# A change to a kernel

A Trainium2 kernel in raw Bass. Each change is traced through the code before it is run; then its result is given, and at the end why.

## The inputs

From the reference program:

~~~python
D_MODEL = 1024
BATCH = 1
SEQ = 512
DEPTH = 2
N_MIXERS = 3
N_A = len(range(0, DEPTH, N_MIXERS))
N_B = len(range(1, DEPTH, N_MIXERS))
N_C = len(range(2, DEPTH, N_MIXERS))
N_SUBLAYERS = 3
N_MOD = 3
CONV_WIDTH = 31
N_HEADS = 16
HEAD_DIM = D_MODEL // N_HEADS
Q_BLOCK = 128
POOL_WINDOWS = (2, 4, 8, 16)
POOL_GROUPS = len(POOL_WINDOWS)
POOL_GROUP_DIM = D_MODEL // POOL_GROUPS
D_FF = ((8 * D_MODEL // 3 + 127) // 128) * 128
EPS = 1e-6
kernel_name = "hybrid_conv_stickbreak_pool_macaron"
_drawn_inputs = setup_inputs
def setup_inputs(seed: int = 0) -> dict:
    key = jax.random.key(seed)
    ks = jax.random.split(key, 26)
    n = lambda k, shape, s: jax.random.normal(k, shape, jnp.float32) * s
    D, F, G = D_MODEL, D_FF, POOL_GROUP_DIM
    return {
        "x": n(ks[0], (BATCH, SEQ, D), 1.0),
        "c": n(ks[1], (BATCH, D), 1.0),
        "cond_w": n(ks[2], (D, D), D ** -0.5),
        "cond_b": n(ks[3], (D,), 0.02),
        "ada_w": n(ks[4], (DEPTH, D, N_SUBLAYERS * N_MOD * D), 0.1 * D ** -0.5),
        "ada_b": n(ks[5], (DEPTH, N_SUBLAYERS * N_MOD * D), 0.02),
        "norm_g": 1.0 + n(ks[6], (DEPTH, N_SUBLAYERS, D), 0.02),
        "ffn_w1": n(ks[7], (DEPTH, 2, D, F), D ** -0.5),
        "ffn_w3": n(ks[8], (DEPTH, 2, D, F), D ** -0.5),
        "ffn_w2": n(ks[9], (DEPTH, 2, F, D), F ** -0.5),
        "a_w_in": n(ks[10], (N_A, D, 2 * D), D ** -0.5),
        "a_b_in": n(ks[11], (N_A, 2 * D), 0.02),
        "a_dw": n(ks[12], (N_A, CONV_WIDTH, D), CONV_WIDTH ** -0.5),
        "a_dw_b": n(ks[13], (N_A, D), 0.02),
        "a_ln_g": 1.0 + n(ks[14], (N_A, D), 0.02),
        "a_ln_b": n(ks[15], (N_A, D), 0.02),
        "a_w_out": n(ks[16], (N_A, D, D), D ** -0.5),
        "a_b_out": n(ks[17], (N_A, D), 0.02),
        "b_w_qkv": n(ks[18], (N_B, D, 3 * D), D ** -0.5),
        "b_q_g": 1.0 + n(ks[19], (N_B, HEAD_DIM), 0.02),
        "b_k_g": 1.0 + n(ks[20], (N_B, HEAD_DIM), 0.02),
        "b_w_o": n(ks[21], (N_B, D, D), D ** -0.5),
        "p_w": n(ks[22], (N_C, POOL_GROUPS, G, G), G ** -0.5),
        "p_b": n(ks[23], (N_C, POOL_GROUPS, G), 0.02),
        "p_scale": 1.0 + n(ks[24], (N_C, D), 0.1),
    }
def setup_inputs(seed=0):
    import zlib
    import numpy as np
    out = dict(_drawn_inputs(seed))
    spreads = {}
    factors = {'cond_b': 8.0,
     'a_b_in': 4.394,
     'a_ln_g': 4.194,
     'a_ln_b': 4.71,
     'a_b_out': 2.816,
     'b_q_g': 8.0,
     'b_k_g': 22.63}
    for name, (base, spread) in spreads.items():
        noise = np.random.default_rng([zlib.crc32(name.encode()), seed]).standard_normal(out[name].shape)
        drawn = base * np.exp(spread * noise) if base else spread * noise
        out[name] = __import__('jax').numpy.asarray(drawn.astype(out[name].dtype))
    for name, factor in factors.items():
        out[name] = (out[name] * factor).astype(out[name].dtype)
    return out
~~~

## The kernel

This version passes the check below. Parts that the changes do not touch are left out, as marked.

~~~python
from contextlib import ExitStack
import numpy as np
import concourse.bass as bass
from concourse import mybir
F32 = mybir.dt.float32
F32R = mybir.dt.float32r
U32 = mybir.dt.uint32
ALU = mybir.AluOpType
ACT = mybir.ActivationFunctionType
P = 128
S = 512
D = 1024
F = 2816
KD = D // P
# ... lines 15 to 17 left out
PB = [5] * KD
TV = [W - 4 * b for b in PB]
# ... lines 20 to 29 left out
SLAB = KD * 2 * P
DOWN = HF * P
GW = 512
# ... lines 33 to 35 left out
N_UP = [0, 50, 88, 142]
N_DOWN = [n + KF for n in N_UP]
N_CONV = N_DOWN[0] + 2 * KD
N_OUT = N_CONV + KD
N_QKV = N_DOWN[2] + 2 * KD
N_WO = N_QKV + 12
assert N_UP[1] == N_OUT + 4 and N_UP[2] == N_DOWN[1] + 2 * KD and N_UP[3] == N_WO + 4
VEC = {}
_at = 0
for _name, _n in (("norm_g", 6 * KD), ("ada_b", 2 * 9 * KD), ("cond_b", KD), ("c", KD), ("b_in", 2 * KD),
                  ("dw_b", KD), ("ln_g", KD), ("ln_b", KD), ("b_out", KD), ("qk_g", 2)):
# ... lines 47 to 61 stand in the diff
        def sb(name, shape, dt=F32):
            return ctx.enter_context(nc.sbuf_tensor(name, shape, dt))
        def sem(name):
            return ctx.enter_context(nc.semaphore(name))
        x = sb("x", [P, KD, S])
        with nc.sbuf_tensor("stk0", [P, 6, S], F32R) as stk0:
            pass
        act_tmp = sb("act_tmp", [P, 2, S])
        with nc.sbuf_tensor("sq_tmp", [P, 2, S], F32) as sq_tmp:
            pass
        parts = sb("parts", [P, 2, S], F32R)
        ss = sb("ss", [P, S])
        ada_acc = sb("ada_acc", [P, GW])
        fac_hi, fac_lo = parts[:, 0, :], parts[:, 1, :]
        ident = sb("ident", [P, P])
        ones = sb("ones", [P, P])
# ... lines 78 to 81 left out
        e_pre = sb("e_pre", [P, KD])
        e_col = sb("e_col", [P, KD])
# ... lines 84 to 90 left out
        raw0 = sb("raw0", [P, SLAB])
        w0 = sb("w0", [P, 2, SLAB], F32R)
        raw = [raw0, None]
        wsp = [w0, None]
        with ExitStack() as scope:
            def ov(name, shape, dt=F32):
                return scope.enter_context(nc.sbuf_tensor(name, shape, dt))
            raw[1] = ov("raw1", [P, SLAB])
            wsp[1] = ov("w1", [P, 2, SLAB], F32R)
            ada_raw = ov("ada_raw", [P, 4, GW])
            g_hi = ov("g_hi", [P, KF, S], F32R)
            g_lo = ov("g_lo", [P, KF, S], F32R)
        with ExitStack() as scope:
            ov("pad_h", [P, 4 * SLAB + 2 * KF * S])
            h_hi = ov("h_hi", [P, KD, S], F32R)
# ... lines 106 to 112 stand in the diff
            u = ov("u", [P, 2, S + W - 1])
            v_odd = ov("v_odd", [P, S])
# ... lines 115 to 150 left out
        ps = ctx.enter_context(nc.psum_tensor("ps", [P, 8, S], F32))
        pair = [[ps[:, 0, :], ps[:, 1, :]], [ps[:, 2, :], ps[:, 3, :]]]
        down_ps = [ps[:, 4, :], ps[:, 5, :]]
        row = ps[:, 6, :]
        ada_ps = ps[:, 7, 0:8]
        ada_rows = ps[:, 7, 0:P].rearrange("p (n r) -> p n r", n=4)
        ada_t = ps[:, 7, P:2 * P]
        mean_row = ps[:, 7, :]
        pivot_row = ps[:, 6, :]
        ln_sq, ln_sum = ps[:, 4, 0:4], ps[:, 0, 0:4]
        pivot_ps = ps[:, 7, 0:4]
        pivot_col, off_sq = st[:, 24:28], st[:, 28:32]
# ... lines 163 to 169 stand in the diff
        con_s = sem("con_in")
        out_s = sem("out_written")
        ones_done = sem("ones_done")
        hi_done = sem("hi_done")
        lo_done = sem("lo_done")
# ... lines 175 to 181 stand in the diff
        e_done = sem("e_done")
        sq_done = sem("sq_done")
        ss_step = sem("ss_step")
# ... lines 185 to 194 left out
        gs_done = sem("gs_done")
# ... lines 196 to 204 left out
        shift_step = sem("shift_step")
        bias_sum = sem("bias_sum")
        bias_done = sem("bias_done")
        fac_kept = sem("fac_kept")
        u0_done = sem("u0_done")
        h_done = sem("h_done")
        h_odd_done = sem("h_odd_done")
# ... lines 212 to 260 left out
        def vcol(name, i, n=1):
            return vec[:, VEC[name] + i:VEC[name] + i + n]
        def mod(layer, sub, which, i=0, n=KD):
            at = ((layer * 3 + sub) * 3 + which) * KD + i
            return mods[:, at:at + n]
# ... lines 266 to 272 left out
        def restack(queue, c, groups):
# ... lines 274 to 277 left out
            for g in groups:
                for j in range(4):
                    at = TV[c] + PB[c] * j
                    queue.dma_start(u_blk[32 * j:32 * j + 32, c % 2, g, 0:n],
                                    u[32 * g:32 * g + 32, c % 2, at:at + n]).then_inc(ublk_s[c % 2], 16)
# ... lines 283 to 287 left out
            return 6 * m
        def entry(m):
# ... lines 290 to 295 stand in the diff
            return (sq_tmp if c % 4 >= 2 else act_tmp)[:, c % 2, :]
        @block.sync
        def _(sp):
            def load(n, src, cols=SLAB):
                if n >= 2:
                    sp.wait_ge(lo_done, n - 1)
                sp.dma_start(raw[n % 2][:, 0:cols], src).then_inc(raw_s[n % 2], 16)
# ... lines 303 to 311 left out
            def ffn_loads(j):
                nb = Q_BODIES[j]
# ... lines 314 to 323 left out
                for lo_i, hi_i in ((1, 7), (7, KD)) if j == 0 else ((1, KD),):
                    with sp.Fori(lo_i, hi_i) as i:
                        for s in range(2):
                            sp.wait_ge(lo_done, N_DOWN[j] + 2 * i - 1 + s)
                            sp.dma_start(raw[s][:, 0:DOWN], down_in[2 * KD * j + 2 * i + s, :, :]) \
                                .then_inc(raw_s[s], 16)
                        if hi_i == 7:
# ... lines 331 to 349 stand in the diff
            sp.wait_ge(x_done, KD)
            sp.dma_start(dw[:, :, :], dw_in).then_inc(dw_s, 16)
            sp.dma_start(dw_blk[:, :], dwb_in).then_inc(dw_s, 16)
            for c in range(KD):
                load(N_CONV + c + 2, mix_in[c + 2, :, :])
                restack(sp, c, (0, 1))
# ... lines 356 to 372 left out
            for c in range(KD):
                at, s_in = stk[c % 2], stk_s[c % 2]
# ... lines 375 to 399 left out
        def _(pool):
            pool.memset(eps_col, EPS).then_inc(ones_done, 1)
            pool.memset(ones[:, :], 1.0).then_inc(ones_done, 1)
            def squares(m, c):
                if c == 0 or c == KD - 1:
                    return
                pool.wait_ge(sq_done, KD * m + c + 1)
                if c > 1:
                    pool.wait_ge(ss_step, ss_steps(m) + c - 1)
                a = sq_tmp[:, 0, :] if c == 1 else ss[:, :]
                pool.tensor_tensor(ss[:, :], a, sq_tmp[:, c % 2, :], ALU.add).then_inc(ss_step, 1)
            def h_odds(m):
                for c in range(1, KD, 2):
# ... lines 413 to 420 stand in the diff
            h_odds(1)
            def v_add(c):
# ... lines 423 to 470 left out
        def _(act):
            def hi(n, cols=SLAB):
                act.wait_ge(raw_s[n % 2], 16 * (n // 2 + 1))
                if n >= 2:
                    act.wait_ge(slab_done, n - 1)
                act.activation(wsp[n % 2][:, 0, 0:cols], raw[n % 2][:, 0:cols], ACT.Copy).then_inc(hi_done, 1)
# ... lines 477 to 484 left out
            def root(m):
# ... lines 486 to 490 left out
                act.activation(st[:, 4:8], row[:, 0:4], ACT.Sqrt, bias=eps_col, scale=1.0 / D) \
                    .then_inc(sqrt_done, 1)
            def entry_high(m, c):
                if c == 0:
                    act.wait_ge(gs_done, (m if m < 2 else m - 1) + 1)
                act.activation(entry(m)[0][:, c, :], x[:, c, :], ACT.Copy, scale=gs[:, c:c + 1]).then_inc(ehi_done, 1)
# ... lines 497 to 503 stand in the diff
                            act.wait_ge(slab_done, FIRST[m] + 1)
                    shift = mod(layer, sub, 0, c, 1)
                    if c % 2:
                        act.activation(t_buf(c), t_buf(c), ACT.Identity, bias=shift).then_inc(hsum_done, 1)
                        act.wait_ge(hsum_done, h_odd_parts(m) + c // 2 + 1)
                        act.activation(h_hi[:, c, :], t_buf(c), ACT.Copy).then_inc(hhi_done, 1)
                    else:
                        act.activation(h_hi[:, c, :], t_buf(c), ACT.Identity, bias=shift).then_inc(hhi_done, 1)
# ... lines 512 to 521 stand in the diff
                    act.activation(tmp, pair[s][0], ACT.Silu).then_inc(silu_done, 1)
                act.wait_ge(g_full, KF * j + 2 * i + s + 1)
                act.activation(g_hi[:, 2 * i + s, :], tmp, ACT.Copy).then_inc(ghi_done, 1)
                if split:
                    act.wait_ge(raw_s[s], 16 * (N_UP[j] // 2 + 2) + 16 * i)
                    act.activation(wsp[s][:, 0, :], raw[s][:, :], ACT.Copy).then_inc(hi_done, 1)
            def ffn(j, m, nxt, last=False):
                nb = Q_BODIES[j]
# ... lines 530 to 539 left out
                for d in range(KD):
# ... lines 541 to 543 left out
                    elif not last:
                        hi(nxt)
                    if not last:
                        square(m, d, x[:, d, :], x_done, KD * max(0, m - 2) + d + 1)
                        entry_high(m, d)
                if not last:
                    hi(nxt + 1)
# ... lines 551 to 562 stand in the diff
            root(1)
            h_his(1, 0, 1)
            def distance(c):
                act.wait_ge(cen_done, c + 1)
# ... lines 567 to 574 stand in the diff
                    act.activation(act_tmp[:, c % 2, :], pair[c % 2][1], ACT.Sigmoid, bias=vcol("b_in", KD + c)) \
                        .then_inc(sig_done, 1)
                if c < KD - 1:
                    hi(N_CONV + c + 2)
# ... lines 579 to 680 left out
        def _(dve):
            def lo(n, cols=SLAB):
# ... lines 683 to 713 stand in the diff
            def factor(m):
                vv, sd, y0, y1 = st[:, 0:4], st[:, 4:8], st[:, 8:12], st[:, 16:20]
                if m == 2:
                    dve.wait_ge(stat_done, m + 1)
                    dve.wait_ge(off_step, 3)
                    dve.scalar_tensor_tensor(out=vv, in0=ln_sq, scalar=1.0 / D, in1=off_sq, op0=ALU.mult,
                                             op1=ALU.subtract).then_inc(vec_step, 1)
                    centre(2)
                    dve.wait_ge(sqrt_done, m + 1)
                else:
                    dve.wait_ge(sqrt_done, m + 1)
                    dve.tensor_scalar(vv, row[:, 0:4], 1.0 / D, EPS, ALU.mult, ALU.add).then_inc(vec_step, 1)
                dve.reciprocal(y0, sd).then_inc(vec_step, 1)
                dve.wait_ge(vec_step, 4 * m + 2)
                dve.tensor_tensor(y1, y0, y0, ALU.mult).then_inc(vec_step, 1)
                dve.wait_ge(vec_step, 4 * m + 3)
                dve.scalar_tensor_tensor(out=y1, in0=y1, scalar=-0.5, in1=vv, op0=ALU.mult, op1=ALU.mult) \
                    .then_inc(vec_step, 1)
                dve.wait_ge(vec_step, 4 * m + 4)
                dve.scalar_tensor_tensor(out=sd, in0=y1, scalar=1.5, in1=y0, op0=ALU.add, op1=ALU.mult) \
                    .then_inc(fac_step, 1)
                dve.wait_ge(fac_step, m + 1)
                dve.tensor_copy(st_r[:, :], sd).then_inc(facr_step, 1)
                for part in range(2):
                    if part == 1:
                        dve.tensor_tensor(y0, sd, f32(st_r[:, :]), ALU.subtract).then_inc(facr_step, 1)
                    dve.wait_ge(facr_step, 2 * m + part + 1)
                    dve.tensor_tensor(
                        (fac_hi, fac_lo)[part].rearrange("p (c m) -> p c m", c=4),
                        ident[:, :].rearrange("p (c m) -> p c m", c=1).broadcast_to((P, 4, P)),
# ... lines 744 to 750 stand in the diff
            def entry_low(m, c):
                dve.wait_ge(ehi_done, KD * ENTRY[m] + c + 1)
                e = entry(m)
                dve.scalar_tensor_tensor(out=e[1][:, c, :], in0=x[:, c, :], scalar=gs[:, c:c + 1],
# ... lines 755 to 763 stand in the diff
                        dve.wait_ge(shift_step, KD * ENTRY[m] + k)
                        dve.scalar_tensor_tensor(out=shift_acc, in0=src, scalar=w, in1=shift_acc, op0=ALU.mult,
                                                 op1=ALU.add).then_inc(shift_step, 1)
            def keep_bias(m):
                dve.wait_ge(bias_sum, ENTRY[m] + 1)
                if m == 1:
                    for b in range(2):
                        dve.tensor_tensor(b0[:, b:b + 1], bias_ps[:, b:b + 1], vcol("b_in", KD * b), ALU.add) \
                            .then_inc(bias_done, 1)
                    dve.drain().then_inc(bias_done, 1)
                else:
                    dve.tensor_copy(b0[:, :], bias_ps).then_inc(bias_done, 1)
            def first_factor(m, dst, src):
                if src is pair[0][0] or src is pair[0][1]:
                    dve.wait_ge(slab_done, FIRST[m] + 1)
# ... lines 779 to 793 stand in the diff
                        elif b >= 4:
                            dve.wait_ge(h_done, h_parts(m) + b // 2 - 1)
                        dve.scalar_tensor_tensor(out=t_buf(b), in0=x[:, b, :], scalar=gs[:, b:b + 1],
                                                 in1=row, op0=ALU.mult, op1=ALU.mult).then_inc(t_done, 1)
                    dve.wait_ge(hhi_done, KD * m + c + 1)
# ... lines 799 to 806 stand in the diff
                dve.wait_ge(gate_done, k)
            def x_add(d, src):
                dve.scalar_tensor_tensor(out=x[:, d, :], in0=src, scalar=gt[:, d:d + 1], in1=x[:, d, :],
                                         op0=ALU.mult, op1=ALU.add).then_inc(x_done, 1)
            def up_step(j, i, s, ada, split=True, take=True, first=None):
# ... lines 812 to 818 stand in the diff
                    dve.wait_ge(silu_done, f + 1)
                    dve.wait_ge(u0_done, 2 * ENTRY[first] + 2)
                    dve.scalar_tensor_tensor(out=tmp, in0=up_tmp[1], scalar=b0[:, 1:2], in1=tmp, op0=ALU.add,
                                             op1=ALU.mult).then_inc(g_full, 1)
                else:
                    dve.wait_ge(silu_done, f + 1)
                    dve.tensor_tensor(tmp, tmp, pair[s][1], ALU.mult).then_inc(g_full, 1)
                dve.wait_ge(ghi_done, f + 1)
                dve.tensor_tensor(g_lo[:, 2 * i + s, :], tmp, f32(g_hi[:, 2 * i + s, :]),
                                  ALU.subtract).then_inc(g_done, 1)
                if split:
                    dve.wait_ge(hi_done, n + 3)
                    dve.tensor_tensor(wsp[s][:, 1, :], raw[s][:, :], f32(wsp[s][:, 0, :]), ALU.subtract) \
                        .then_inc(lo_done, 1)
                else:
                    lo(N_DOWN[j] + s, DOWN)
                if ada:
                    q = Q_FFN[j] + i
                    if s == 0 and take:
                        ada_take(q - 1)
                    dve.wait_ge(ada_s, 16 * (2 * q - 11 + s))
# ... lines 840 to 851 stand in the diff
                            up_step(j, i, s, True)
                if nb < 10:
                    with dve.Fori(max(nb, 1), 10) as i:
                        for s in range(2):
                            up_step(j, i, s, False)
# ... lines 857 to 863 left out
                for d in range(KD):
# ... lines 865 to 876 left out
                    if j == 0 and 1 <= d <= 6:
# ... lines 878 to 881 left out
                        ada_half(q, s, ada_raw, ada_acc[:, :])
                if nb == 11:
                    ada_take(Q_FFN[j] + 10 if j else Q_DOWN + 2)
                if m:
                    entry_low(m, KD - 1)
# ... lines 887 to 908 stand in the diff
                b = slice(32 * j, 32 * j + 32)
                dve.tensor_copy(eye_blk[b, :], ident[b, b]).then_inc(eye_done, 1)
# ... lines 911 to 918 left out
            def taps(c, lo_t, hi_t):
                for t in range(lo_t, hi_t):
                    src = u[:, c % 2, t:t + S]
                    w = dw[:, c, t:t + 1]
                    dst = v[:, c, :] if t % 2 == 0 else v_odd[:, :]
# ... lines 924 to 936 left out
            def from_pivot(c):
                dve.wait_ge(pivot_done, 1)
                dve.wait_ge(v_done, c + 1)
                dve.scalar_tensor_tensor(out=prod[:, c, :], in0=pivot_row, scalar=-1.0 / (PIVOT * P), in1=v[:, c, :],
                                         op0=ALU.mult, op1=ALU.add).then_inc(cen_done, 1)
            first_factor(1, prod[:, 0, :], pair[0][1]).then_inc(u0_done, 1)
            first_factor(1, prod[:, 1, :], pair[0][0]).then_inc(u0_done, 1)
            for c in range(KD):
                dve.wait_ge(sig_done, c + 1)
                if c >= 2:
                    dve.wait_ge(ublk_s[c % 2], 256 * (c // 2))
# ... lines 948 to 954 stand in the diff
                dve.wait_ge(u_done, c + 1)
                taps(c, 0, 1)
                if c < KD - 1:
                    lo(N_CONV + c + 2)
# ... lines 959 to 1137 left out
        def _(pe):
# ... lines 1139 to 1142 left out
            def two_chunks(slot, banks, m=None, between=None, at_k=2):
                w = wsp[slot]
                for k in range(KD):
                    if k == at_k and between:
                        between()
                    at = [slice((2 * k + b) * P, (2 * k + b + 1) * P) for b in range(2)]
# ... lines 1149 to 1162 left out
                    for b in range(2):
                        last = pe.matmul(banks[b], w[:, 0, at[b]], h_lo[:, k, :], start=False, stop=(k == KD - 1),
                                         skip_group_check=True)
                return last
            def first_slab(m):
                hi_, lo_ = entry(m)
                w = wsp[0]
                if m in (3, 6):
                    pe.wait_ge(x_done, KD * (m - 2) + KD - 2)
# ... lines 1172 to 1180 stand in the diff
                        at = slice((2 * k + b) * P, (2 * k + b + 1) * P)
                        last = triple(pair[0][b], w[:, 0, at], w[:, 1, at], hi_[:, k, :], lo_[:, k, :],
                                      k == 0, k == KD - 1)
                    if k < KD - 1:
                        last.then_inc(e_used, 1)
                return last
            def bias_sums(m):
                pe.wait_ge(shift_step, KD * (ENTRY[m] + 1))
                if m in (1, 4):
                    pe.wait_ge(mod_done, (Q_DOWN + 2 if m == 1 else Q_FFN[1] + 10) + 1)
                for b in range(2):
                    last = pe.matmul(bias_ps[:, b:b + 1], shift_acc[:, b * P:(b + 1) * P], ones[:, 0:1], start=True,
                                     stop=True, skip_group_check=True)
                last.then_inc(bias_sum, 1)
            def two_chunks_in_turn(slot, banks):
                w = wsp[slot]
                for b in range(2):
                    for k in range(KD):
                        at = slice((2 * k + b) * P, (2 * k + b + 1) * P)
# ... lines 1200 to 1205 left out
            def sums(m):
                def add(src, first, sem_):
                    for c in range(4):
                        last = pe.matmul(row[:, c:c + 1], src[:, c * P:(c + 1) * P], ones[:, 0:1],
                                         start=(first and c == 0), stop=not first, skip_group_check=True)
                    if sem_ is not None:
                        last.then_inc(sem_, 1)
                pe.wait_ge(ss_step, ss_steps(m) + 6)
                add(ss, True, None)
                pe.wait_ge(sq_done, KD * m + KD)
                add(sq_tmp[:, 1, :], False, stat_done)
            def spread(m):
                pe.wait_ge(rdiag_done, 2 * m + 1)
                pe.matmul(row, ones_r[:, :], fac_hi, start=True, stop=False)
                pe.wait_ge(rdiag_done, 2 * m + 2)
                pe.matmul(row, ones_r[:, :], fac_lo, start=False, stop=True).then_inc(row_done, 1)
            def ada_reduce(q):
                pe.wait_ge(ada_step, 8 * q + (STEP0 - 40))
                for b in range(4):
                    last = pe.matmul(ada_rows[32 * b:32 * b + 32, :, :], ones[:, 0:32],
# ... lines 1226 to 1250 stand in the diff
                reduce_ = (lambda: ada_reduce(Q_FFN[j] + i - 1)) if ada and s == 1 else None
# ... lines 1252 to 1263 stand in the diff
                            up_step(j, i, s, None, True)
                if nb < 11:
                    with pe.Fori(nb + 1, 11) as i:
                        for s in range(2):
                            up_step(j, i, s, None, False)
                with pe.Fori(0, KD // 2) as i:
                    for s in range(2):
                        for half in range(2):
# ... lines 1272 to 1274 left out
                            for k in range(HF):
                                at = slice(k * P, (k + 1) * P)
# ... lines 1277 to 1279 left out
                            last.then_inc(slab_done, 1)
                    if j == 0:
                        ada_reduce(Q_DOWN - 1 + i)
                if j and nb == 11:
# ... lines 1284 to 1294 stand in the diff
                if c >= 2:
                    pe.wait_ge(u_done, c - 1)
                if c == 0:
                    first_slab(1).then_inc(slab_done, 1)
                    return
                two_chunks(c % 2, pair[c % 2], 1 if c == 1 else None, pivot if c == PIVOT + 1 else None, 4) \
                    .then_inc(slab_done, 1)
# ... lines 1302 to 1310 left out
            def conv_taps(c):
# ... lines 1312 to 1315 left out
                for t in range(PB[c]):
                    for g in range(4):
                        at = (g * PB[c] + t) * 32
                        last = pe.matmul(ps[32 * g:32 * g + 32, 4 + c % 2, :], taps_w[:, c % 2, at:at + 32],
                                         u_blk[:, c % 2, g, t:t + S], start=(t == 0), stop=(t == PB[c] - 1),
                                         skip_group_check=True)
# ... lines 1322 to 1363 left out
            for s in range(12):
# ... lines 1365 to 1370 left out
                else:
# ... lines 1372 to 1374 left out
                    for c in range(4):
                        dst = pair[s % 2][c // 2][:, 256 * (c % 2):256 * (c % 2) + 256]
                        for k in range(KD):
                            at = slice(2 * P * k, 2 * P * (k + 1))
# ... lines 1379 to 1390 left out
            def logits(t, p):
# ... lines 1392 to 1394 left out
                at = stk[c2 % 2]
# ... lines 1396 to 1406 left out
                for c in blocks:
                    keys = slice(P * c, P * (c + 1))
                    seen = slice(P * c, S)
                    for part in range(2):
                        last = pe.matmul(zps[:, span(base, c, P * c)], at[:, half, keys],
                                         at[:, 2 + 2 * half + part, seen], start=False, stop=False,
                                         skip_group_check=True)
# ... lines 1414 to 1518 left out
~~~

## The check

Each version is built for the chip and then run in the instruction-level simulator with its race detector on. The run must end, and the outputs must be finite and agree with the reference within bounds. A version can fail by a data race, a semaphore race, a deadlock, NaN or inf, wrong values, a read of memory that it has not written, or a refusal by the build. The simulator fills memory that was never written with NaN and refuses most reads of bytes that still belong to an earlier tile.

## Change 1, to the kernel above

~~~diff
--- before.py
+++ after.py
@@ -47,15 +47,17 @@
     VEC[_name] = _at
     _at += _n
 NVEC = _at
-START_ROWS = [6, 6, 6, 7, 7, 7]
-STEP0 = sum(START_ROWS)
+START = [0, 1, 4, 5, 2, 3]
+START_AT = [(0, 1), (2, 3), (4, 5), (6, 7), (8, 9), (0, 1)]
+START_USE = [1, 1, 1, 1, 1, 2]
+STEP0 = 1
 Q_FFN = [6, 20, 31]
 Q_BODIES = [11, 11, 7, 0]
 Q_DOWN = 17
-ENTRY = {1: 0, 3: 1, 4: 2, 5: 3, 6: 4}
-FIRST = {1: N_CONV, 3: N_UP[1], 4: N_UP[2], 5: N_QKV, 6: N_UP[3]}
-FFN_ENTRY = [None, 3, 4, 6]
-MODS = {1: (0, 1), 3: (0, 2), 4: (1, 0), 5: (1, 1), 6: (1, 2)}
+ENTRY = {0: 0, 1: 1, 3: 2, 4: 3, 5: 4, 6: 5}
+FIRST = {0: N_UP[0], 1: N_CONV, 3: N_UP[1], 4: N_UP[2], 5: N_QKV, 6: N_UP[3]}
+FFN_ENTRY = [0, 3, 4, 6]
+MODS = {0: (0, 0), 1: (0, 1), 3: (0, 2), 4: (1, 0), 5: (1, 1), 6: (1, 2)}
 def trunk(nc, x_in, up_in, down_in, mix_in, ada_in, vec_in, dw_in, dwb_in, con_in, ind_in, sel_in, out):
     ctx = ExitStack()
     with ctx:
@@ -106,7 +108,7 @@
             h_lo = ov("h_lo", [P, KD, S], F32R)
         with ExitStack() as scope:
             ov("pad_a", [P, 4 * SLAB])
-            stage = [ov(f"stage{i}", [P, 4, GW]) for i in range(6)]
+            stage = [ov(f"stage{i}", [P, 4, GW]) for i in range(10)]
         with ExitStack() as scope:
             ov("pad_b", [P, 4 * SLAB])
             v = ov("v", [P, KD, S])
@@ -163,7 +165,7 @@
         zps = ps[:, :, :].rearrange("p b s -> p (b s)")
         x_in_s = [sem(f"x_in{i}") for i in range(2)]
         vec_s = sem("vec_in")
-        stage_s = [sem(f"stage_in{i}") for i in range(6)]
+        stage_s = [sem(f"stage_in{i}") for i in range(10)]
         raw_s = [sem("raw0_in"), sem("raw1_in")]
         ada_s = sem("ada_in")
         dw_s = sem("dw_in")
@@ -175,7 +177,6 @@
         slab_done = sem("slab_done")
         half_done = sem("half_done")
         ada_step = sem("ada_step")
-        start_pe = sem("start_pe")
         ada_col = sem("ada_col")
         ada_sum = sem("ada_sum")
         mod_done = sem("mod_done")
@@ -290,6 +291,11 @@
             return (e_hi, e_lo) if m in (3, 6) else (h_hi, h_lo)
         shift_acc = act_tmp[:, 1, 0:2 * P]
         bias_ps = ps[:, 7, 16:18]
+        c_wide, e_wide = (ada_acc[:, 32 * KD * i:32 * KD * (i + 1)].rearrange("p (k r) -> p k r", r=32) for i in range(2))
+        def wide(ap):
+            return ap.rearrange("p (k r) -> p k r", r=1).broadcast_to((P, KD, 32))
+        def bias_steps(m):
+            return ENTRY[m] + 1 + (2 if m else 0)
         def qk_square(c):
             return (sq_tmp if c % 4 >= 2 else sq_qk)[:, c % 2, :]
         def t_buf(c):
@@ -331,19 +337,24 @@
                             load_ada(2 * Q_DOWN - 1 + i)
             sp.dma_start(vec[:, :], vec_in).then_inc(vec_s, 16)
             sp.dma_start(ident[:, :], con_in[:, 0, :]).then_inc(vec_s, 16)
-            for a in range(12):
-                g = a // 2 - 3
-                if a >= 6:
-                    sp.wait_ge(ada_step, sum(START_ROWS[:g]) + (START_ROWS[g] if a % 2 else 4))
-                if a >= 6 and a % 2:
-                    sp.wait_ge(start_pe, g + 1)
-                sp.dma_start(stage[a % 6][:, :, :].rearrange("p k n -> p (k n)"), ada_in[a, :, :]) \
-                    .then_inc(stage_s[a % 6], 16)
-                if a == 5:
-                    for i in range(2):
-                        sp.dma_start(x[:, 4 * i:4 * i + 4, :], x_in[:, 4 * i:4 * i + 4, :]).then_inc(x_in_s[i], 16)
-            for s in range(2):
-                load(N_UP[0] + s, up_in[s, :, :])
+            def load_group(n):
+                for s in range(2):
+                    b, a = START_AT[n][s], 2 * START[n] + s
+                    if START_USE[n] == 2:
+                        sp.wait_ge(ada_sum, 1)
+                    sp.dma_start(stage[b][:, :, :].rearrange("p k n -> p (k n)"), ada_in[a, :, :]).then_inc(stage_s[b], 16)
+            load_group(0)
+            load_group(1)
+            for i in range(2):
+                sp.dma_start(x[:, 4 * i:4 * i + 4, :], x_in[:, 4 * i:4 * i + 4, :]).then_inc(x_in_s[i], 16)
+            load(N_UP[0], up_in[0, :, :])
+            load_group(2)
+            load_group(3)
+            load(N_UP[0] + 1, up_in[1, :, :])
+            load_group(4)
+            load_group(5)
+            sp.wait_ge(ada_sum, 2)
+            sp.dma_start(stage[2][:, :, :].rearrange("p k n -> p (k n)"), up_in[0, :, :]).then_inc(stage_s[2], 16)
             ffn_loads(0)
             for c in range(2):
                 load(N_CONV + c, mix_in[c, :, :])
@@ -413,8 +424,6 @@
                     pool.wait_ge(hhi_done, KD * m + c + 1)
                     pool.tensor_tensor(h_lo[:, c, :], t_buf(c), f32(h_hi[:, c, :]), ALU.subtract) \
                         .then_inc(h_odd_done, 1)
-            for c in range(KD):
-                squares(0, c)
             h_odds(0)
             for c in range(KD):
                 squares(1, c)
@@ -497,7 +506,7 @@
             def h_his(m, layer, sub):
                 for c in range(KD):
                     act.wait_ge(t_done, KD * m + c + 1)
-                    if m and entry(m)[0] is h_hi:
+                    if entry(m)[0] is h_hi:
                         if c < KD - 1:
                             act.wait_ge(e_used, (KD - 1) * ENTRY[m] + c + 1)
                         else:
@@ -512,10 +521,10 @@
             def up_step(j, i, s, split=True, first=None):
                 n = N_UP[j] + 2 * i + s
                 tmp = act_tmp[:, s, :]
-                if first:
+                if first is not None:
                     tmp = up_tmp[0]
                     act.wait_ge(u0_done, 2 * ENTRY[first] + 1)
-                    act.wait_ge(bias_done, ENTRY[first] + 1)
+                    act.wait_ge(bias_done, bias_steps(first))
                     act.activation(tmp, tmp, ACT.Silu, bias=b0[:, 0:1]).then_inc(silu_done, 1)
                 else:
                     act.wait_ge(slab_done, n + 1)
@@ -551,12 +560,15 @@
             act.wait_ge(ones_done, 2)
             act.activation(st[:, 21:22], ones[:, 0:1], ACT.Silu)
             act.wait_ge(mod_done, 2)
+            act.activation(e_wide, wide(e_pre[:, :]), ACT.Silu).then_inc(e_done, 1)
             act.activation(e_col[:, :], e_pre[:, :], ACT.Silu).then_inc(e_done, 1)
             for c in range(KD):
                 square(0, c, x[:, c, :], x_in_s[c // 4], 16)
+            hi(N_UP[0])
             table()
+            for c in range(KD):
+                entry_high(0, c)
             root(0)
-            hi(N_UP[0])
             hi(N_UP[0] + 1)
             h_his(0, 0, 0)
             ffn(0, 1, N_CONV)
@@ -567,8 +579,8 @@
                 act.activation(prod[:, c, :], prod[:, c, :], ACT.Square).then_inc(sq_done, 1)
             for c in range(KD):
                 if c == 0:
-                    act.wait_ge(u0_done, 1)
-                    act.wait_ge(bias_done, 3)
+                    act.wait_ge(u0_done, 2 * ENTRY[1] + 1)
+                    act.wait_ge(bias_done, bias_steps(1))
                     act.activation(prod[:, 0, :], prod[:, 0, :], ACT.Sigmoid, bias=b0[:, 1:2]).then_inc(sig_done, 1)
                 else:
                     act.wait_ge(slab_done, N_CONV + c + 1)
@@ -683,31 +695,29 @@
                 dve.wait_ge(hi_done, n + 1)
                 dve.tensor_tensor(wsp[n % 2][:, 1, 0:cols], raw[n % 2][:, 0:cols], f32(wsp[n % 2][:, 0, 0:cols]), ALU.subtract) \
                     .then_inc(lo_done, 1)
-            def ada_half(q, s, buf, acc, rows=4):
-                for k in range(rows):
-                    a = (sum(START_ROWS[:q]) if isinstance(q, int) and q < 6 else 8 * q + (STEP0 - 48)) + 4 * s + k
-                    col = 4 * s + k
-                    w = e_col[:, col:col + 1] if not isinstance(q, int) or q >= 2 else vcol("c", col)
+            def ada_half(q, s, buf, acc):
+                for k in range(4):
+                    a = 8 * q + (STEP0 - 48) + 4 * s + k
+                    w = e_col[:, 4 * s + k:4 * s + k + 1]
                     if s == 0 and k == 0:
                         dve.tensor_scalar(acc, buf[:, k, :], w, None, ALU.mult).then_inc(ada_step, 1)
                     else:
                         dve.wait_ge(ada_step, a)
                         dve.scalar_tensor_tensor(out=acc, in0=buf[:, k, :], scalar=w, in1=acc, op0=ALU.mult,
                                                  op1=ALU.add).then_inc(ada_step, 1)
-            def ada_take(q):
-                dve.wait_ge(ada_sum, q + 1)
+            def ada_take(q, n=None):
+                n = q if n is None else n
+                dve.wait_ge(ada_sum, n + 1)
                 if isinstance(q, int) and q < 2:
                     dst, b = e_pre[:, 4 * q:4 * q + 4], vcol("cond_b", 4 * q, 4)
                 else:
                     dst = mods[:, :].rearrange("p (g n) -> p g n", n=4)[:, q - 2, :]
                     b = vcol("ada_b", 0, 144).rearrange("p (g n) -> p g n", n=4)[:, q - 2, :]
-                if not isinstance(q, int) or q >= 6:
-                    dve.transpose(ada_t, ps[:, 7, 0:P]).then_inc(ada_col, 1)
-                    dve.wait_ge(ada_col, q - 5)
-                    dve.tensor_tensor(dst, ada_t.rearrange("p (n r) -> p n r", n=4)[:, :, 0], b, ALU.add) \
-                        .then_inc(mod_done, 1)
-                    return
-                dve.tensor_tensor(dst, ada_ps.rearrange("p (n b) -> p n b", b=2)[:, :, 0], b, ALU.add).then_inc(mod_done, 1)
+                dve.transpose(ada_t, ps[:, 7, 0:P]).then_inc(ada_col, 1)
+                dve.wait_ge(ada_col, n + 1)
+                dve.tensor_tensor(dst, ada_t.rearrange("p (n r) -> p n r", n=4)[:, :, 0], b, ALU.add).then_inc(mod_done, 1)
+            def start_take(n):
+                ada_take(START[n], n)
             def centre(c):
                 dve.scalar_tensor_tensor(out=v[:, c, :], in0=mean_row, scalar=-1.0 / D, in1=v[:, c, :], op0=ALU.mult,
                                          op1=ALU.add).then_inc(vc_done, 1)
@@ -744,7 +754,7 @@
                         (f32(st_r[:, :]), y0)[part].rearrange("p (c m) -> p c m", m=1).broadcast_to((P, 4, P)),
                         ALU.mult).then_inc(rdiag_done, 1)
             def gains(m, layer, sub):
-                dve.wait_ge(mod_done, 2 + 18 * layer + 6 * sub + 4)
+                dve.wait_ge(mod_done, 2 + 18 * layer + 6 * sub + 4 if m else 4)
                 dve.scalar_tensor_tensor(out=gs[:, :], in0=mod(layer, sub, 1), scalar=1.0,
                                          in1=vcol("norm_g", (3 * layer + sub) * KD, KD), op0=ALU.add,
                                          op1=ALU.mult).then_inc(gs_done, 1)
@@ -755,9 +765,13 @@
                                          in1=f32(e[0][:, c, :]), op0=ALU.mult, op1=ALU.subtract).then_inc(elo_done, 1)
             def shift_sums(m):
                 n = FIRST[m]
-                dve.wait_ge(raw_s[0], 16 * (n // 2 + 1))
+                if m:
+                    dve.wait_ge(raw_s[0], 16 * (n // 2 + 1))
+                else:
+                    dve.wait_ge(stage_s[2], 32)
+                slab = raw[0] if m else stage[2][:, :, :].rearrange("p k n -> p (k n)")
                 for k in range(KD):
-                    src, w = raw[0][:, 2 * k * P:2 * (k + 1) * P], mod(*MODS[m], 0, k, 1)
+                    src, w = slab[:, 2 * k * P:2 * (k + 1) * P], mod(*MODS[m], 0, k, 1)
                     if k == 0:
                         dve.tensor_scalar(shift_acc, src, w, None, ALU.mult).then_inc(shift_step, 1)
                     else:
@@ -779,15 +793,20 @@
                 dve.wait_ge(fac_kept, ENTRY[m] + 1)
                 return dve.tensor_tensor(dst, src, ss[:, :], ALU.mult)
             def h_lows(m, layer, sub):
+                factor(m)
+                if m == 0:
+                    start_take(4)
+                lo(FIRST[m] + 1)
                 if m:
-                    factor(m)
-                    lo(FIRST[m] + 1)
                     keep_bias(m)
-                else:
-                    gains(m, layer, sub)
                 dve.wait_ge(gs_done, (m if m < 2 else m - 1) + 1)
                 dve.wait_ge(row_done, m + 1)
                 for c in range(0, KD, 2):
+                    if m == 0 and c == 0:
+                        dve.wait_ge(mod_done, 5)
+                    if m == 0 and c == 4:
+                        start_take(5)
+                        dve.wait_ge(mod_done, 6)
                     for b in (c, c + 1):
                         if b >= 4 and b % 2:
                             dve.wait_ge(h_odd_done, h_odd_parts(m) + b // 2 - 1)
@@ -799,8 +818,11 @@
                     dve.scalar_tensor_tensor(out=h_lo[:, c, :], in0=t_buf(c), scalar=mod(layer, sub, 0, c, 1),
                                              in1=f32(h_hi[:, c, :]), op0=ALU.add, op1=ALU.subtract) \
                         .then_inc(h_done, 1)
-                if m:
-                    dve.tensor_copy(ss[:, :], row).then_inc(fac_kept, 1)
+                dve.tensor_copy(ss[:, :], row).then_inc(fac_kept, 1)
+                if m == 0:
+                    dve.wait_ge(h_odd_done, 3)
+                    shift_sums(0)
+                    keep_bias(0)
             def gate(layer, sub, k, factor_):
                 dve.wait_ge(mod_done, 2 + 18 * layer + 6 * sub + 6)
                 dve.tensor_scalar(gt[:, :], mod(layer, sub, 2), 1.0, factor_, ALU.add, ALU.mult).then_inc(gate_done, 1)
@@ -812,7 +834,7 @@
                 n = N_UP[j] + 2 * i + s
                 f = KF * j + 2 * i + s
                 tmp = act_tmp[:, s, :]
-                if first:
+                if first is not None:
                     tmp = up_tmp[0]
                     first_factor(first, up_tmp[0], pair[0][0]).then_inc(u0_done, 1)
                     first_factor(first, up_tmp[1], pair[0][1]).then_inc(u0_done, 1)
@@ -840,12 +862,8 @@
                     ada_half(q, s, ada_raw, ada_acc[:, :])
             def ffn(j, k, layer, sub, nxt, last=False, m=None):
                 nb = Q_BODIES[j]
-                if nb:
-                    for s in range(2):
-                        up_step(j, 0, s, True, take=False, first=FFN_ENTRY[j] if s == 0 else None)
-                elif FFN_ENTRY[j]:
-                    for s in range(2):
-                        up_step(j, 0, s, False, first=FFN_ENTRY[j] if s == 0 else None)
+                for s in range(2):
+                    up_step(j, 0, s, bool(nb), take=False, first=FFN_ENTRY[j] if s == 0 else None)
                 if nb:
                     with dve.Fori(1, min(nb, 10)) as i:
                         for s in range(2):
@@ -887,22 +905,24 @@
             dve.wait_ge(ones_done, 2)
             dve.tensor_copy(ones_r[:, :], ones[:, :]).then_inc(ones_done, 1)
             dve.wait_ge(vec_s, 32)
-            for q in range(6):
-                if q == 2:
-                    ada_take(1)
-                    dve.wait_ge(e_done, 1)
-                dve.wait_ge(stage_s[2 * q % 6], 16 * (q // 3 + 1))
-                ada_half(q, 0, stage[2 * q % 6], act_tmp[:, q % 2, :])
-                if q == 5:
-                    factor(0)
-                if q >= 1 and q != 2:
-                    ada_take(q - 1)
-                dve.wait_ge(stage_s[(2 * q + 1) % 6], 16 * (q // 3 + 1))
-                ada_half(q, 1, stage[(2 * q + 1) % 6], act_tmp[:, q % 2, :], rows=START_ROWS[q] - 4)
+            dve.tensor_copy(c_wide, wide(vcol("c", 0, KD))).then_inc(ada_step, 1)
+            start_take(0)
+            start_take(1)
+            dve.wait_ge(e_done, 2)
+            for c in range(1, KD - 1):
+                dve.wait_ge(sq_done, c + 1)
+                if c > 1:
+                    dve.wait_ge(ss_step, c - 1)
+                a = sq_tmp[:, 0, :] if c == 1 else ss[:, :]
+                dve.tensor_tensor(ss[:, :], a, sq_tmp[:, c % 2, :], ALU.add).then_inc(ss_step, 1)
             lo(N_UP[0])
-            ada_take(5)
+            start_take(2)
+            start_take(3)
+            gains(0, 0, 0)
+            dve.wait_ge(gs_done, 1)
+            for c in range(KD):
+                entry_low(0, c)
             h_lows(0, 0, 0)
-            lo(N_UP[0] + 1)
             ffn(0, 1, 0, 0, N_CONV, m=1)
             h_lows(1, 0, 1)
             for j in range(4):
@@ -948,7 +968,7 @@
                     dve.wait_ge(tap_one, c - 1)
                 value, bias, gate_ = pair[c % 2][0], vcol("b_in", c), act_tmp[:, c % 2, :]
                 if c == 0:
-                    dve.wait_ge(u0_done, 2)
+                    dve.wait_ge(u0_done, 2 * ENTRY[1] + 2)
                     value, bias, gate_ = prod[:, 1, :], b0[:, 0:1], prod[:, 0, :]
                 dve.scalar_tensor_tensor(out=u[:, c % 2, W - 1:], in0=value, scalar=bias, in1=gate_, op0=ALU.add,
                                          op1=ALU.mult).then_inc(u_done, 1)
@@ -1172,9 +1192,12 @@
                 for k in range(KD):
                     if k == 2:
                         sums(m)
+                    if k == 4 and m == 0:
+                        start_group(4)
                     if k == 5:
                         spread(m)
-                        bias_sums(m)
+                        if m:
+                            bias_sums(m)
                     pe.wait_ge(ehi_done, KD * ENTRY[m] + k + 1)
                     pe.wait_ge(elo_done, KD * ENTRY[m] + k + 1)
                     for b in range(2):
@@ -1226,25 +1249,22 @@
                                      ada_acc[:, :].rearrange("p (n b r) -> p n b r", n=4, b=4)[:, :, b, :],
                                      start=True, stop=True, skip_group_check=True)
                 last.then_inc(ada_sum, 1)
-            def start_group(q, between=None):
-                if q == 2:
+            def start_group(n):
+                if n == 0:
+                    pe.wait_ge(ada_step, 1)
+                if n == 2:
                     pe.wait_ge(e_done, 1)
-                pe.wait_ge(stage_s[(2 * q + 1) % 6], 16 * (q // 3 + 1))
-                if q >= 1:
-                    pe.wait_ge(mod_done, q)
-                w = stage[(2 * q + 1) % 6]
-                for c in range(4):
-                    for k in range(START_ROWS[q] - 4, 4):
-                        b = e_col[:, 4 + k:5 + k] if q >= 2 else vcol("c", 4 + k)
-                        last = pe.matmul(ada_ps[:, 2 * c:2 * c + 1], w[:, k, c * P:(c + 1) * P], b,
-                                         start=(c == 0 and k == START_ROWS[q] - 4), stop=False, skip_group_check=True)
-                last.then_inc(start_pe, 1)
-                if between:
-                    between()
-                pe.wait_ge(ada_step, sum(START_ROWS[:q + 1]))
-                for c in range(4):
-                    last = pe.matmul(ada_ps[:, 2 * c:2 * c + 1], act_tmp[:, q % 2, c * P:(c + 1) * P], ones[:, 0:1],
-                                     start=False, stop=True, skip_group_check=True)
+                if n >= 1:
+                    pe.wait_ge(mod_done, n)
+                for s in range(2):
+                    at = START_AT[n][s]
+                    pe.wait_ge(stage_s[at], 16 * START_USE[n])
+                    w = stage[at][:, :, :].rearrange("p k (n b r) -> p k n b r", n=4, b=4)
+                    for k in range(4):
+                        for b in range(4):
+                            last = pe.matmul(ada_rows[32 * b:32 * b + 32, :, :],
+                                             (c_wide if n < 2 else e_wide)[:, 4 * s + k, :], w[:, k, :, b, :],
+                                             start=(s == 0 and k == 0), stop=(s == 1 and k == 3), skip_group_check=True)
                 last.then_inc(ada_sum, 1)
             def up_step(j, i, s, m, ada):
                 pe.wait_ge(lo_done, N_UP[j] + 2 * i + s + 1)
@@ -1252,12 +1272,13 @@
                 two_chunks(s, pair[s], m, reduce_).then_inc(slab_done, 1)
             def ffn(j, m):
                 nb = Q_BODIES[j]
-                if m:
-                    pe.wait_ge(lo_done, N_UP[j] + 1)
-                    first_slab(m).then_inc(slab_done, 1)
-                else:
-                    up_step(j, 0, 0, m, False)
-                up_step(j, 0, 1, m if m else None, False)
+                pe.wait_ge(lo_done, N_UP[j] + 1)
+                first_slab(m).then_inc(slab_done, 1)
+                if m == 0:
+                    start_group(5)
+                up_step(j, 0, 1, m, False)
+                if m == 0:
+                    bias_sums(0)
                 if nb:
                     with pe.Fori(1, min(nb + 1, 11)) as i:
                         for s in range(2):
@@ -1284,11 +1305,11 @@
                     ada_reduce(Q_FFN[j] + 10)
             pe.wait_ge(ones_done, 3)
             pe.wait_ge(vec_s, 32)
-            for q in range(4):
-                start_group(q)
-            sums(0)
-            start_group(4)
-            start_group(5, lambda: spread(0))
+            for n in range(4):
+                start_group(n)
+            pe.wait_ge(lo_done, 1)
+            for _ in range(8):
+                pe.matmul(down_ps[1], w0[:, 0, 0:P], w0[:, 0, 0:S], start=True, stop=True, skip_group_check=True)
             ffn(0, 0)
             def conv_in(c):
                 pe.wait_ge(lo_done, N_CONV + c + 1)
~~~

### Trace

1. The diff in order.
 - START, START_AT, START_USE and STEP0=1 replace START_ROWS. ENTRY, FIRST and MODS gain m=0, and every other ENTRY rises by one.
 - `stage` and `stage_s` grow from 6 to 10; `start_pe` goes.
 - `c_wide`/`e_wide` are views of `ada_acc`; `bias_steps` is new.
 - SP loads by group and puts a second copy of `up_in[0]` in `stage[2]`.
 - Pool drops `squares(0, c)`; ACT writes `e_wide`, runs `entry_high(0, c)` and changes its bias waits.
 - DVE: `ada_take` always transposes; `start_take`; the square sums; `entry_low(0)`; `shift_sums(0)`; `keep_bias(0)`.
 - PE: `start_group` writes `ada_rows` in bank 7; `first_slab(0)`, `bias_sums(0)` and eight matmuls to bank 5 are added.

2. Overlay space. SLAB is 2048 floats and N_UP[1]=50 gives KF=22. `stage` begins 8192 floats in and ends at 8192+20480=28672. `g_hi` and `g_lo` end at 8192+22528=30720, where `h_hi` begins. Stages therefore touch only g memory, not raw1, w1 or h. The overlay does not grow past the existing one.

3. Wide views. `ada_acc` has 512 columns; c_wide takes 0:256 and e_wide takes 256:512. DVE writes c_wide after `vec_s` 32 and increments `ada_step` to 1, for which PE waits at n=0. ACT writes e_wide after `mod_done` 2, when both halves of `e_pre` exist; PE waits for `e_done` 1 at n=2, and that increment is on e_wide. The bytes are written before the first read.

4. Layout of a group. For n=0, s=0, k=0, the four b write `ada_rows[32*b:32*b+32]`, each 128 columns of bank 7 in its own quadrant. The Trainium skill's PSUM page says a first matmul clears the bank over only the quadrants written, so four starts do not clear each other. The last trip is s=1, k=3, the 8th term. Row block b holds column n*128+32b+r at (n,r); the 32x32 transpose moves it to partition 32b+r, column 32n. `[:, :, 0]` takes it. Values agree with the chunk layout.

5. Group order. START=[0,1,4,5,2,3]: takes 0 and 1 fill e_pre, takes 2 and 3 fill mods 8:16 (scale), takes 4 and 5 fill mods 0:8 (shift). `gains(0)` waits for `mod_done` 4, enough for scale. Does ACT read shift too early? Chunk 0 needs t_done 1, issued after mod_done 5; chunk 4 needs t_done 5, after mod_done 6. Both halves are covered.

6. Slot reuse. Group 5 reloads stages 0 and 1 after `ada_sum` 1, when group 0 has been read, and PE waits for 32. `stage[2]` is reloaded after ada_sum 2, when group 1 has been read, and DVE waits for 32. The earlier wait of 16 cannot meet the second DMA, because that DMA is issued only after the reader passed. ACT overwrites stage 0 through g_hi[0] only after g_full, which DVE raises after `start_take(5)` and `shift_sums(0)`.

7. Counts. Six groups raise `ada_sum` to 6, and their six takes raise `ada_col` and `mod_done` to 6. For q=6, the first `ada_half` needs a=2 at k=1 (49-48+1) and gets 1+1. It ends at 9; `ada_reduce(6)` waits for 48+1-40=9. The take waits for 7. The first ada_half overwrites e_wide, but DVE has seen ada_sum 6, so PE finished reading it.

8. Square sums on DVE. ACT squares c=0 and 1; DVE at c=1 waits for sq_done 2 and adds both. At c=2 it waits for ss_step 1, and at c=6 for ss_step 5. The total is six, as `sums(0)` needs with `6 * m`. Can Pool's increment to 7 mix in? It waits for sq_done 10, raised in the down loop, long after DVE's six. Closed.

9. Start-up cycle? DVE runs `lo(0)` before start_take(2), and lo(0) needs hi(0), which ACT issues after its squares. DVE's adds precede that. PE start_group(3) waits for mod_done 3 and follows; PE then waits for lo_done 1. The eight matmuls read w0's hi part, 0:128 and 0:512, written before lo_done 1, and go to bank 5, unread then. No cycle.

10. Entry phase. ACT runs entry_high 0..7 after gs_done 1, then `root(0)`. PE at k=2 runs sums, needing ss_step 6 and sq_done 8. At k=4 start_group(4) needs mod_done 4. At k=5 spread needs rdiag from `factor(0)`, which DVE runs before start_take(4). DVE then waits for ada_sum 5, already issued ahead of spread. At c=4 DVE waits for ada_sum 6, which PE supplies after first_slab; that needs mod_done 5, given at take 4. h_lows has no earlier wait on PE's second slab. The ring is open.

11. h_hi over e_hi. The condition now includes m=0: chunk c waits for e_used c+1, chunk 7 for slab_done 1. DVE and Pool write h_lo only after hhi_done c+1, which carries the same guard.

12. `shift_acc` is act_tmp[1], also t_buf(1) and t_buf(5). DVE waits for `h_odd_done` 3, Pool's c=5; ACT's use precedes it. t_buf(7) is sq_tmp. Then does ACT's up_step(0,0,1) overwrite act_tmp[1] while PE's bias_sums(0) reads it? Its own wait, slab_done 2, fires before bias_sums. However ACT's preceding up_step(0,0,0) waits for bias_done 1, which needs bias_sum 1. Ordered.

13. Bank 7 sharing. `bias_ps` is columns 16:18, inside ada_rows. bias_sums(0) waits for shift_step 8, after take 5 on DVE. The next writer, ada_reduce(6), waits for ada_step 9, after `keep_bias(0)`. No two engines meet there.

14. Bias counts. m=0 gives 1; m=1 gives three more, total 4 = 1+1+2; m=3 waits for 2+1+2=5. u0_done for m=1 is 3 and 4, after two at m=0. fac_kept 1 and 2 match ENTRY+1. Pair[0] is overwritten by slab 2 only after lo_done 3, which DVE raises after both first_factor reads.

15. Left out: the body of `load_ada`, the place of `up_tmp`, and the waits of m=5. If up_tmp shares sq_tmp, keep_bias(0) follows PE's whole second slab and so Pool's last odd chunk. No printed line contradicts the rest.

16. Weighing. No fault survives. The riskiest access is ACT's write of act_tmp[1] against PE's read of shift_acc, closed by `act.wait_ge(bias_done, bias_steps(first))`. The remaining doubt is an unprinted constant that depends on the shifted counts. The version is expected to pass.

Verdict before the run: it passes the check (chance of passing: 83 in 100).

### Result

The version passed the check. It also gave the right result on a Trainium2 chip.

## Why change 1 passed

A near version failed with a data race:

~~~text
RaceCondition: Single-core race (core 0)
READ(raw0) without proper synchronization with prior op WRITE(raw0) that updates raw0_in to 32, but this READ only waited on raw0_in >= 16. The prior op is SDMA packets on HWDGE queue of SP (qSPDynamicHW) engines 0,1,2,3,4,5,6,7,8,9,10,11,12,13,14,15 (#18 on engine 0).
Prior Instruction I-88 :  SP DMACopy out=[dt.float32@raw0_set:[[2048, 128], [1, 2048]], R64[SP_bcreg0_lo:SP_bcreg0_hi]] in=[dt.float32@up_d_set:R[SP_tmp_86][[2048, 128], [1, 2048]], R64[SP_bcreg0_lo:SP_bcreg0_hi]] queue=qSPDynamicHW mode=Copy oob_is_err=True cce_op=AluOpType.bypass single_packet=False ant_dge_precooked=True  update:S[raw0_in]+=16
[cut]
~~~

From that version to this one:

~~~diff
--- before.py
+++ after.py
@@ -354,4 +354,6 @@
             load_group(4)
             load_group(5)
+            sp.wait_ge(ada_sum, 2)
+            sp.dma_start(stage[2][:, :, :].rearrange("p k n -> p (k n)"), up_in[0, :, :]).then_inc(stage_s[2], 16)
             ffn_loads(0)
             for c in range(2):
@@ -764,7 +766,11 @@
             def shift_sums(m):
                 n = FIRST[m]
-                dve.wait_ge(raw_s[0], 16 * (n // 2 + 1))
+                if m:
+                    dve.wait_ge(raw_s[0], 16 * (n // 2 + 1))
+                else:
+                    dve.wait_ge(stage_s[2], 32)
+                slab = raw[0] if m else stage[2][:, :, :].rearrange("p k n -> p (k n)")
                 for k in range(KD):
-                    src, w = raw[0][:, 2 * k * P:2 * (k + 1) * P], mod(*MODS[m], 0, k, 1)
+                    src, w = slab[:, 2 * k * P:2 * (k + 1) * P], mod(*MODS[m], 0, k, 1)
                     if k == 0:
                         dve.tensor_scalar(shift_acc, src, w, None, ALU.mult).then_inc(shift_step, 1)
~~~

The fragile place is `shift_sums(0)`, which `h_lows` runs late, after `dve.wait_ge(h_odd_done, 3)`. By then DVE has long executed `lo(N_UP[0])`, which raises `lo_done` to 1. The printed `load` lets slab n reuse its raw buffer after `lo_done` n - 1, so slab 2 may enter `raw0` at `lo_done` 1. The exact up-slab loop lines are left out.

The near version read `raw[0]` there after waiting for only 16. Its message names a READ of `raw0` that waited for `raw0_in >= 16`, and I-88, an SP DMA from `up_d_set` that brings `raw0_in` to 32. The message does not name the reader; it is likely a DVE instruction of `shift_sums(0)`.

The passing version reads a second copy of slab 0: `slab = raw[0] if m else stage[2]...`. SP issues that copy after `sp.wait_ge(ada_sum, 2)`, when PE has finished group 1, the earlier user of `stage[2]`. DVE waits with `dve.wait_ge(stage_s[2], 32)`, the full count of both DMAs. `g_hi` reuses those bytes only after DVE's `g_full`, later than `shift_sums(0)`.

The deciding rule comes from the message and the code: a read is unordered with a refill that its semaphore wait does not cover and that nothing holds back until the read is done.

The trace in hindsight. The forecast was right. Step 6 decided it for the changed lines: `stage[2]` is reloaded after `ada_sum` 2, and DVE waits for 32. It did not say why `raw0` could no longer serve, namely the slab 2 refill allowed once `lo_done` is 1, so the central risk was closed without being named.



The pass settles, for the simulator, the doubts of step 15 about left-out constants and waits. The separate chip run gave the right result. The placement of `up_tmp` in step 15 was a guess, and step 8 took `ss_steps` from a bare `return 6 * m` whose `def` line is left out.

To carry over. When a change moves a read of a double-buffered slab later, check whether the increment that frees the buffer has already fired before that read. If a private copy replaces it, check the copy's wait for the slot's last reader and the full semaphore count at the new reader.
